# A change to a kernel

A Trainium2 kernel in raw Bass. Each change is traced through the code before it is run; then its result is given, and at the end why.

## The inputs

From the reference program:

~~~python
D_MODEL = 1024
BATCH = 1
SEQ = 256
DEPTH = 1
FOURIER_GROUPS = 4
FOURIER_GROUP_DIM = 128
D_FOURIER = FOURIER_GROUPS * FOURIER_GROUP_DIM
D_CONV = D_MODEL
CONV_WIDTH = 3
N_BRANCHES = 2
D_IN_PROJ = D_FOURIER + 3 * D_CONV + N_BRANCHES * D_MODEL
N_EXPERTS = 16
EC_CAPACITY = 2
D_EXPERT = 2048
N_MOD = 6
RMS_EPS = 1e-6
HEAD_DIM = 64
NSA_HEADS = 8
NSA_KV_GROUPS = 2
NSA_HPG = NSA_HEADS // NSA_KV_GROUPS
NSA_WIDTH = NSA_HEADS * HEAD_DIM
NSA_KV_WIDTH = NSA_KV_GROUPS * HEAD_DIM
CMP_LEN = 32
CMP_STRIDE = 16
CMP_HIDDEN = 2 * HEAD_DIM
SLC_BLOCK = 64
SLC_TOPN = 16
WINDOW = 512
MOBA_HEADS = 8
MOBA_WIDTH = MOBA_HEADS * HEAD_DIM
MOBA_BLOCK = 256
MOBA_TOPK = 3
TOTAL_HEADS = NSA_HEADS + MOBA_HEADS
Q_CHUNK = 32
COL_WIDTHS = (NSA_WIDTH, 6 * NSA_KV_WIDTH, 3 * NSA_HEADS, NSA_WIDTH, 3 * MOBA_WIDTH, MOBA_WIDTH, 2 * D_MODEL)
IN_COLS = NSA_WIDTH + 6 * NSA_KV_WIDTH + 3 * NSA_HEADS + NSA_WIDTH + 3 * MOBA_WIDTH + MOBA_WIDTH + 2 * D_MODEL
DEPTH_3 = 2
def setup_inputs(seed=0):
    out = dict(first_inputs(seed))
    for name, value in second_inputs(seed + 1).items():
        if name != "x":
            out[name + "_2"] = value
    for name, value in third_inputs(seed + 2).items():
        if name != "x":
            out[name + "_3"] = value
    return out
def setup_inputs(seed=0):
    import zlib
    import numpy as np
    out = dict(_drawn_inputs(seed))
    spreads = {}
    factors = {'g_norm_mix': 3.807,
     'b_gate': 8.0,
     'g_norm_moe': 5.534,
     'b_router': 8.0,
     'cmp_pe_k_2': 8.0,
     'na_rpb_3': 6.211,
     'diff_lambda_3': 6.296,
     'diff_subln_3': 2.78,
     'mla_q_norm_3': 8.0,
     'mla_kv_norm_3': 8.0}
    for name, (base, spread) in spreads.items():
        noise = np.random.default_rng([zlib.crc32(name.encode()), seed]).standard_normal(out[name].shape)
        drawn = base * np.exp(spread * noise) if base else spread * noise
        out[name] = __import__('jax').numpy.asarray(drawn.astype(out[name].dtype))
    for name, factor in factors.items():
        out[name] = (out[name] * factor).astype(out[name].dtype)
    return out
~~~

## The kernel

This version passes the check below. Parts that the changes do not touch are left out, as marked.

~~~python
import math
from contextlib import ExitStack
import numpy as np
import concourse.bass as bass
from concourse import mybir
ALU = mybir.AluOpType
ACT = mybir.ActivationFunctionType
AX_X = mybir.AxisListType.X
F32 = mybir.dt.float32
F32R = mybir.dt.float32r
P = 128
T = 256
TT = T // P
D = 1024
# ... lines 15 to 22 left out
BIG = 1e30
NHEAD = 16
HD = 64
NCMP = (T - 32) // 16 + 1
DFF = ((8 * D + 3 * 256 - 1) // (3 * 256)) * 256
FT = DFF // P
LAYERS = 2
# ... lines 30 to 32 left out
GRID_W, NA_ROWS, NA_COLS = 64, 8, 16
NA_SPAN = T // GRID_W
REL = 2 * T
NAREL = 2 * GRID_W
# ... lines 37 to 43 left out
def build_constants():
# ... lines 45 to 58 left out
    c["nawin"] = np.tile(np.where(out, BIG, 0.0), (2, NA_SPAN))
# ... lines 60 to 67 left out
    mult = sum(((np.abs(rel) <= w // 2) & (rel % d == 0)).astype(np.int64) for w, d in NDIL)
    add = np.zeros((P, REL))
# ... lines 70 to 72 left out
    at, pos = {}, 0
    for n in names:
        at[n] = (pos, c[n].shape[1])
# ... lines 76 to 83 left out
    return kept, at, dft, np.concatenate([tri, slots], axis=1).astype(np.float32), \
        np.concatenate([hot, add], axis=1).astype(np.float32)
def slope(i):
    return float(np.float32(2.0 ** (-8.0 * (i + 1) / NHEAD)))
def names(prefix, n):
    return [f"{prefix}{i}" for i in range(n)]
PIECES = (names("ada", 12) + names("n1_", 4) + names("uf", 2) + names("dfta", 4) + names("dftb", 2)
# ... lines 91 to 98 stand in the diff
LP = (names("n4_", 4) + ["qa0", "ka0", "va0", "qb0", "kb0", "vb0", "qc0", "kc0", "vc0", "cq", "ckv", "kr", "cqT", "ckvT"]
      + names("uq", 2) + names("ukv", 2) + names("qm", 2) + names("km", 2) + names("mix", 4) + names("wo3_", 4)
      + names("n5_", 4) + names("gu", 22) + names("down", 4))
# ... lines 102 to 118 left out
NJ3 = len(JOBS3)
# ... lines 120 to 163 left out
CH3 += [(f"dn{i}", L3AT[f"dn{i // 2}"], 2, D, 0, D, 2 * D * (i % 2), f"dn{i}") for i in range(11)]
assert len(CH3) % 2 == 0
C1AT, C2AT, C3AT = ({c[0]: i for i, c in enumerate(ch)} for ch in (CH1, CH2, CH3))
# ... lines 167 to 173 stand in the diff
for _i, _n in enumerate(_tail):
    PLAN2.append(("piece", _n))
    PLAN2 += [("job", j) for j in range(len(JOBS2) * _i // len(_tail), len(JOBS2) * (_i + 1) // len(_tail))]
def program(nc, a, cst_at, out):
    with ExitStack() as ctx:
        def sb(name, cols, parts=P):
            return ctx.enter_context(nc.sbuf_tensor(name, [parts, cols], F32))[:, :]
        def sem(name):
            return ctx.enter_context(nc.semaphore(name))
        def dram(name, shape):
            return nc.dram_tensor(name, shape, F32, kind="Internal").ap()
        def twice(name, cols):
            with nc.sbuf_tensor(name, [P, cols], F32) as t:
                t = t[:, :]
            return t, ctx.enter_context(nc.sbuf_tensor(name + "_r", [P, cols], F32R))[:, :]
        ring, ring_r = twice("ring", RINGM * SLOT)
        x = sb("x", TT * D).rearrange("p (t d) -> p t d", t=TT)
        xR = ctx.enter_context(nc.sbuf_tensor("xR", [P, 2 * KT * T], F32R))[:, :].rearrange("p (c k t) -> p c k t", c=2, k=KT)
# ... lines 192 to 197 left out
        psum = ctx.enter_context(nc.psum_tensor("psum", [P, 8, 512], F32))[:, :, :]
        def K(name):
            o, n = cst_at[name]
            return cst[:, o:o + n]
        def R(at, kt, c=2):
            return arena_r[:, at:at + c * kt * T].rearrange("p (c k t) -> p c k t", c=c, k=kt)
        ident, ones = K("ident"), K("ones")
# ... lines 205 to 270 left out
        zA = p2(D).rearrange("p (t n) -> p t n", t=TT)
        p2.at = 3 * D
# ... lines 273 to 278 left out
        hk = p2(64).rearrange("p (c n) -> p c n", c=2)
        kcT = p2(32)
        vcn = p2(2 * HD).rearrange("p (g n) -> p g n", g=2)
        vs = p2(TT * P).rearrange("p (t n) -> p t n", t=TT)
        vw = p2(TT * P).rearrange("p (t n) -> p t n", t=TT)
# ... lines 284 to 291 left out
        mBT = p2(KT * T).rearrange("p (k t) -> p k t", k=KT)
        xn3 = mAT.rearrange("p k t -> p (k t)").rearrange("p (t d) -> p t d", t=TT)
# ... lines 294 to 301 stand in the diff
        p3.at = 3 * D
        qk = p3(12 * T).rearrange("p (k t) -> p k t", k=12)
        mixR = R(3 * D, KT)
# ... lines 305 to 315 left out
        mix = p3(TT * D).rearrange("p (t d) -> p t d", t=TT)
        rp_ = mt2[:, 0:512]
        rp = rp_.rearrange("p (c t h n) -> p c t h n", c=4, t=TT, h=4)
        hsq = rp_.rearrange("p (t h n) -> p t h n", t=TT, h=4)
        rk = mt2[:, 512:512 + 4 * TT * 16].rearrange("p (c t n) -> p c t n", c=4, t=TT)
        pbuf3 = p3(2 * T).rearrange("p (b n) -> p b n", b=2)
        act_end = 3 * D + 2 * FT * T
        assert p3.at <= act_end
# ... lines 324 to 332 stand in the diff
            _p[0] += n
            assert _p[0] <= 512
            return stat[:, _p[0] - n:_p[0]]
        neghalf = small(2)
        mod = small(48)
        Am, Bm, Af, Bf = small(8), small(8), small(8), small(8)
# ... lines 339 to 345 stand in the diff
        subg = small(LAYERS * HD).rearrange("p (l n) -> p l n", l=LAYERS)
        hstat = small(16)
# ... lines 348 to 354 stand in the diff
        na_rep = dram("na_rep", (LAYERS * 4 * 7, GRID_W * NAREL))
        w_ready = [sem(f"w_ready{i}") for i in range(RING)]
# ... lines 357 to 385 left out
        w3_dn = sem("w3_dn")
        n3_sq, n3_ms, n3_rstd, n3_xn = (sem(n) for n in ("n3_sq", "n3_ms", "n3_rstd", "n3_xn"))
# ... lines 388 to 394 stand in the diff
        y_out = sem("y_out")
        act_done = sem("act_done")
        k_s, k_min, k_exp, k_t, k_p, k_o, k_done = (sem(n) for n in ("k_s", "k_min", "k_exp", "k_t", "k_p", "k_o", "k_done"))
        in_post = sem("in_post")
        kb_done, gn_done, m_done, y_done, x4_done = (sem(n) for n in ("kb_done", "gn_done", "m_done", "y_done", "x4_done"))
        j_s, j_min, j_exp, j_t, j_p, j_o, j_done = (sem(n) for n in ("j_s", "j_min", "j_exp", "j_t", "j_p", "j_o", "j_done"))
# ... lines 401 to 405 left out
        def chunk(blk, c):
            _, n, kt, width, c0, cols, at, _ = (CH1, CH2, CH3)[blk][c]
            lo = (n % RING) * SLOT + at
            w, low = (t[:, lo:lo + kt * width].rearrange("p (k c) -> p k c", k=kt)[:, :, c0:c0 + cols]
                      for t in (ring, ring_r))
            h0 = RING * SLOT + (c % 2) * 2048
            high = ring_r[:, h0:h0 + kt * cols].rearrange("p (k c) -> p k c", k=kt)
# ... lines 413 to 426 left out
        def bank_free(eng, i, l=None):
            if i >= 4:
                if l is None:
                    eng.wait_ge(g_free[i % 4], i // 4)
# ... lines 431 to 437 stand in the diff
                    eng.wait_ge(g3_free[i % 4], l * (LPN // 4) + (i // 4 + 1))
        def G(i):
            return psum[:, i % 4, :]
# ... lines 441 to 454 left out
            def ahead(self, c):
                n = len((CH1, CH2, CH3)[self.blk])
                while self.next <= min(c + 2, n - 1):
                    self.split(self.next)
                    self.next += 1
        class High(Splitter):
            def split(self, c):
# ... lines 462 to 471 left out
                w, high, _ = chunk(blk, c)
                for k in halves(blk, c):
                    nc.scalar.copy(high[:, k, :], w[:, k, :]).then_inc(c_high[blk], 1)
        class Low(Splitter):
            def split(self, c):
                blk, l = self.blk, self.l
                w, high, low = chunk(blk, c)
                base = 0 if l is None else l * (2 * len(CH3))
                for i, k in enumerate(halves(blk, c)):
                    self.eng.wait_ge(c_high[blk], base + (2 * c + i + 1))
                    nc.vector.tensor_tensor(low[:, k, :], w[:, k, :], high[:, k, :].bitcast(F32),
                                            ALU.subtract).then_inc(c_low[blk], 1)
        def job3(j, l):
            kind, h, c, t = JOBS3[j]
            qs = slice(t * P, t * P + P)
            if kind == "mla":
                return dict(q=qmT[0:96, h, qs], k=kmT[0:96, h, :], widths=[P] * TT, bias=None,
                            v=[vd[:, i, h * HD:h * HD + HD] for i in range(TT)],
                            out=mix[:, t, 768 + h * HD:832 + h * HD], coef=None, first=True)
            b = ("na", "diff", "dil").index(kind)
            lo, n = (HD * (h % 2), HD) if kind != "diff" else (HD * (h % 2) + 32 * c, 32)
            bias = nab[:, h, t, :] if kind == "na" else t5b[:, h + 4 * (kind == "dil"), t, :]
            return dict(q=qk[lo:lo + n, 4 * b + h // 2, qs], k=qk[lo:lo + n, 4 * b + 2 + h // 2, :], widths=[P] * TT,
                        bias=bias, v=[v3[:, b, i, h * HD:h * HD + HD] for i in range(TT)],
                        out=mix[:, t, 256 * b + h * HD:256 * b + h * HD + HD],
                        coef=lamneg[:, bass.ds(l, 1)] if c else None, first=c == 0)
        def job2(j):
            br, h, t = JOBS2[j]
            lo = HD * (h % 2)
            g = h // 4
            qs = slice(t * P, t * P + P)
            part_ = slice(lo, lo + HD)
            out_ = (oB if br == "moba" else oA)[:, t, h * HD:h * HD + HD]
            dist = K("dist")[:, 0:P] if t == 0 else K("dist")[:, P:P + T]
            nk = P * (t + 1)
            if br == "cmp":
                return dict(q=qaT[part_, h // 2, qs], k=kcT[part_, g * NCMP:(g + 1) * NCMP], widths=[NCMP],
                            dist=K("cmpdist")[:, 16 * t:16 * t + NCMP], slope=slope(2 * h),
                            v=[vcn[0:NCMP, g, :]], out=out_, coef=gn[:, t, h:h + 1], first=True)
            if br == "moba":
                return dict(q=qbT[part_, h // 2, qs], k=kbT[part_, h // 2, 0:nk], widths=[P] * (t + 1), dist=dist,
                            slope=slope(2 * h + 1), v=[vbn[:, i, h * HD:h * HD + HD] for i in range(t + 1)],
                            out=out_, coef=None, first=True)
            kk, vv, i = (ksT, vs, 1) if br == "slc" else (kwT, vw, 2)
            return dict(q=qaT[part_, h // 2, qs], k=kk[part_, g, 0:nk], widths=[P] * (t + 1), dist=dist,
                        slope=slope(2 * h), v=[vv[:, u, g * HD:g * HD + HD] for u in range(t + 1)],
                        out=out_, coef=gn[:, t, 8 * i + h:8 * i + h + 1], first=False)
# ... lines 519 to 673 left out
        def _(pool):
# ... lines 675 to 678 left out
            nc.gpsimd.memset(halfs, -0.5).then_inc(consts_set, 1)
            def rstd_of(k):
                pool.wait_ge(n_sq, 2 * k + 2)
                nc.gpsimd.tensor_scalar(rstd, ssq, 1.0 / D, EPS, ALU.mult, ALU.add).then_inc(n_ms, 1)
# ... lines 683 to 685 left out
                nc.gpsimd.tensor_tensor(rstd, rstd, neghalf, ALU.pow).then_inc(n_rstd, 1)
# ... lines 687 to 697 left out
            pool.dma_start(na_rep.rearrange("r (q n) -> r q n", q=GRID_W),
                           na_row.unsqueeze(1).broadcast_to([56, GRID_W, NAREL])).then_inc(rel_na, 16)
            pool.wait_ge(rel_st, 16)
            pool.dma_start(t5_rep[:, 0:P * REL].rearrange("r (q n) -> r q n", q=P),
                           t5_row.unsqueeze(1).broadcast_to([8, P, REL])).then_inc(rel_rep, 16)
# ... lines 703 to 707 left out
            nc.gpsimd.memset(acc.rearrange("p t d -> p (t d)"), 0.0).then_inc(e_acc, 1)
            rstd_of(2)
# ... lines 710 to 741 stand in the diff
                for t in range(TT):
                    nc.scalar.activation(xn[:, t, :], src[:, t, :], ACT.Square,
                                         accum_out=ssq[:, t:t + 1]).then_inc(sq, 1)
            act.wait_ge(v_cols, 1)
            act.wait_ge(consts_set, 2)
            nc.scalar.activation(csil[:, :, 0:1], vec1[:, 64:72].unsqueeze(2), ACT.Silu).then_inc(c_act, 1)
# ... lines 748 to 750 left out
            nc.scalar.activation(lamexp, lamsum, ACT.Exp).then_inc(lam_e, 1)
            for u in range(12):
# ... lines 753 to 756 left out
                nc.scalar.copy(part[:, u % 2, :], G(i)).then_inc(g_free[i % 4], 1)
            high = High(act, 0)
# ... lines 759 to 765 left out
            for g in range(4):
                i = AT[f"dfta{g}"]
                piece(act, i)
                nc.scalar.copy(Bcs[:, g, :], G(i)).then_inc(g_free[i % 4], 1)
# ... lines 770 to 778 left out
            for b, (nm, dstT) in enumerate((("ga", gaT), ("gb", gbT))):
                for h in range(4):
# ... lines 781 to 783 left out
                    for m in range(2):
                        k = 2 * h + m
                        o = nc.scalar.activation(dstT[:, k, :], G(i)[:, m * T:m * T + T], ACT.Sigmoid,
                                                 bias=vec1[:, 96 + 8 * b + k:97 + 8 * b + k])
# ... lines 788 to 795 left out
            for h in range(4):
                i = AT[f"h2n{h}"]
                piece(act, i)
                nc.scalar.copy(h2n[:, h // 2, 512 * (h % 2):512 * (h % 2) + 512], G(i)).then_inc(g_free[i % 4], 1)
# ... lines 800 to 803 left out
            with act.Fori(0, NE) as e:
                act.wait_ge(e_unit, e * UPE + 4)
                nc.scalar.activation(sil, psum[:, 0, :], ACT.Silu).then_inc(e_sil, 1)
                act.wait_ge(e_hTp, e + 1)
                nc.scalar.copy(hT.rearrange("p s n -> p (s n)"), psum[:, 3, :]).then_inc(e_hT, 1)
                act.wait_ge(e_unit, e * UPE + UPE)
                nc.scalar.copy(ysb, psum[:, 2, 0:T]).then_inc(e_y, 1)
# ... lines 811 to 814 left out
            high = High(act, 1)
            high.ahead(-1)
            def take(name, d, func=ACT.Copy, scale=1.0, src=None, l=None):
                i = AT[name] if l is None else LAT[name]
                piece(act, i, l)
                src = G(i) if src is None else src(G(i))
                free = g_free if l is None else g3_free
                return nc.scalar.activation(d, src, func, scale=scale).then_inc(free[i % 4], 1)
            def two(g):
# ... lines 824 to 829 left out
            high.ahead(C2AT["ksvs"])
            take("vs", vs, src=lambda g: two(g[:, 0:2 * P]))
            high.ahead(C2AT["kwvw"])
# ... lines 833 to 849 stand in the diff
                act.wait_ge(turned, base + (j + 1))
                if j >= 2:
                    act.wait_ge(used, base + (j - 1))
                w = J["widths"]
                d = pbuf[0:w[0], b, 0:len(w) * P]
# ... lines 855 to 869 stand in the diff
                elif n[:2] == "kb":
                    take(n, kbT[:, 2 * h:2 * h + 2, :], src=two)
                elif n[:2] == "vb":
# ... lines 873 to 879 stand in the diff
                        high.ahead(C2AT[f"{nm}{h}"])
            for h in range(4):
                high.ahead(C2AT[f"wo2_{h}"])
# ... lines 883 to 885 left out
            Q = {"qa0": (0, -SC), "ka0": (2, 1.0), "qb0": (4, -((HD // 2) ** -0.5)), "kb0": (6, 1.0), "qc0": (8, -SC),
                 "kc0": (10, 1.0)}
            with act.Fori(0, LAYERS) as l:
                act.wait_ge(x4_done, l + 1)
                squares(mix, sq=n3_sq)
                high = High(act, 2, l)
# ... lines 892 to 900 stand in the diff
                        high.ahead(C3AT[c])
                    if n in Q:
                        at, sc = Q[n]
# ... lines 904 to 910 left out
                    elif n == "kr":
                        take(n, krn, src=lambda g: two(g[:, 0:64]), l=l)
                        nc.scalar.drain()
                        for t in range(TT):
                            nc.scalar.activation(cqT[:, t, :], cqn[:, t, :], ACT.Square,
                                                 accum_out=hstat[:, t:t + 1]).then_inc(h_sq, 1)
                            nc.scalar.activation(ckvT[:, 0, t * P:t * P + P], ckvn[:, t, :], ACT.Square,
                                                 accum_out=hstat[:, 2 + t:3 + t]).then_inc(h_sq, 1)
# ... lines 919 to 922 left out
                    elif n[:3] == "ukv":
# ... lines 924 to 928 left out
                        nc.scalar.copy(vd[:, t, :].rearrange("p (h n) -> p h n", h=4),
                                       g[:, :, 1, :]).then_inc(g3_free[i % 4], 1)
# ... lines 931 to 937 stand in the diff
                squares(mix, sq=n3_sq)
                for i in range(11):
# ... lines 940 to 946 left out
            act.wait_ge(x4_done, LAYERS + 1)
            squares(mix, sq=n3_sq)
        @block.tensor
        def _(pe):
            def mm(o, l, r, s=True, e=True):
                return nc.tensor.matmul(o, l, r, start=s, stop=e)
# ... lines 953 to 981 left out
            def rows3(i, blk, name, xs, l=None, c0=0, width=256):
                wh, wl = split_ready(blk, name, l)
                kt = wh.shape[1]
                bank_free(pe, i, l)
                for t in range(TT):
                    ts = slice(t * P, t * P + P)
                    o = product(G(i)[:, t * width:(t + 1) * width],
                                [((xs[0][:, k, ts], xs[1][:, k, ts]),
                                  (wh[:, k, c0:c0 + width], wl[:, k, c0:c0 + width]), k == 0, k == kt - 1)
                                 for k in range(kt)])
                return ready(o, l)
# ... lines 993 to 1165 left out
            cols3(AT["kc"], 1, "kc", xs)
            cols3(AT["ks"], 1, "ksvs", xs, ms=1)
            rows3(AT["vs"], 1, "ksvs", xs, c0=P, width=P)
# ... lines 1169 to 1174 stand in the diff
            pe.wait_ge(kb_done, 1)
            for c in range(2):
                w = W(U2AT["w1"], 16, P, 2048 * c)
# ... lines 1178 to 1183 stand in the diff
            w = slot(U2AT["kvwg"])[:, KT * 280:KT * 280 + 3 * HD]
            mm(G(i)[:, 0:2 * NCMP], w[:, 0:P], hk[:, 0, 0:2 * NCMP]).then_inc(g_ready, 1)
            i = AT["vcn"]
# ... lines 1187 to 1189 left out
            o.then_inc(g_ready, 1)
            def scores(j, J, s_, m_, base=0):
# ... lines 1192 to 1204 stand in the diff
                pe.wait_ge(p_, base + (j + 1))
                if j >= 1:
                    pe.wait_ge(d_, base + j)
                n = len(J["widths"])
                for i, w in enumerate(J["widths"]):
                    o = mm(psum[:, 7, 0:HD], pbuf[0:w, j % 2, i * P:i * P + P], J["v"][i], i == 0, i == n - 1)
                o.then_inc(o_, 1)
            NJ = len(JOBS2)
            taken(pe, *[AT[n] for n in ("qa0", "qa1", "ks", "kw", "vs", "vw", "kcT", "vcn")])
            for kind, n in PLAN2:
                if kind == "job":
# ... lines 1216 to 1230 stand in the diff
                bank_free(pe, i)
                src = (oA, oB)[h // 2]
# ... lines 1233 to 1246 left out
            with pe.Fori(0, LAYERS) as l:
                def unit3(n):
                    pe.wait_ge(w3_ready[n % RING], landed3(n, l))
                def W3(n, kt, c, at=0):
                    return slot(n)[:, at:at + kt * c].rearrange("p (k c) -> p k c", k=kt)
# ... lines 1252 to 1258 stand in the diff
                    if kind == "job":
                        br = JOBS3[n][0]
                        if br not in done:
                            done.add(br)
                            need = {"na": ("qa0", "ka0", "va0"), "diff": ("qb0", "kb0", "vb0"),
# ... lines 1264 to 1273 stand in the diff
                        (rows3 if n[0] == "v" or n == "cq" else cols3)(i, 2, n, xs, l)
                    elif n == "ckv":
# ... lines 1276 to 1299 left out
                    else:
                        pe.wait_ge(rope_q if n[0] == "q" else rope_k, l + 1)
                        bank_free(pe, i, l)
                        for m in range(2):
                            for t in range(TT):
# ... lines 1305 to 1313 stand in the diff
                for h in range(4):
                    rows3(LAT[f"wo3_{h}"], 2, f"wo3_{h}", (mixR[:, 0], mixR[:, 1]), l)
# ... lines 1316 to 1336 left out
        def _(dve):
            v = nc.vector
            xs = (xR[:, 0], xR[:, 1])
# ... lines 1340 to 1535 left out
            v.tensor_tensor(x, x, acc, ALU.add).then_inc(x2_done, 1)
# ... lines 1537 to 1541 left out
            low = Low(dve, 1)
# ... lines 1543 to 1570 left out
            doubled("ks", ksT)
            low.ahead(C2AT["ksvs"])
# ... lines 1573 to 1602 stand in the diff
                if J["coef"] is not None:
                    v.tensor_tensor(jrec[:, b:b + 1], jrec[:, b:b + 1], J["coef"], ALU.mult)
                    v.drain()
                dve.wait_ge(o_, base + (j + 1))
                if J["first"]:
                    v.tensor_scalar(J["out"], psum[:, 7, 0:HD], jrec[:, b:b + 1], None, ALU.mult).then_inc(d_, 1)
                else:
                    v.scalar_tensor_tensor(J["out"], psum[:, 7, 0:HD], jrec[:, b:b + 1], J["out"],
# ... lines 1611 to 1622 stand in the diff
            v.tensor_tensor(oA, oA, zA, ALU.mult)
            v.tensor_tensor(oB, oB, zB, ALU.mult).then_inc(y_done, 1)
# ... lines 1625 to 1628 left out
            for q in range(2):
                for nm, gate in (("wa", mAT), ("wb", mBT)):
                    for h in (2 * q, 2 * q + 1):
# ... lines 1632 to 1637 left out
                        if nm == "wb":
# ... lines 1639 to 1642 left out
                            parts(temp(h), xs, slice(2 * h, 2 * h + 2)).then_inc(m_done, 1)
# ... lines 1644 to 1646 left out
            dve.wait_ge(n_rstd, 5)
            for t in range(TT):
# ... lines 1649 to 1654 stand in the diff
                v.drain()
                v.tensor_copy(Am, vec2[:, bass.ds(l * KT + 8, KT)])
# ... lines 1657 to 1660 left out
                def normed3(need):
                    dve.wait_ge(n3_rstd, need)
                    for t in range(TT):
                        o = v.tensor_scalar(mix[:, t, :], x[:, t, :], rstd[:, t:t + 1], None, ALU.mult)
                    o.then_inc(n3_xn, 1)
# ... lines 1666 to 1684 stand in the diff
                        low.ahead(C3AT[c])
                    if n == "kr":
                        dve.wait_ge(h_rstd, l + 1)
# ... lines 1688 to 1701 left out
                    elif n == "uq1":
# ... lines 1703 to 1710 left out
                        v.tensor_tensor(x2, rp[:, 2, :, :, :], rp[:, 3, :, :, :], ALU.add).then_inc(rope_q, 1)
                    elif n == "ukv1":
# ... lines 1713 to 1715 left out
                            v.tensor_tensor(rk[:, c, :, :], u, f, ALU.mult)
                        v.drain()
# ... lines 1718 to 1737 stand in the diff
                    parts(pair(G(i)), (mixR[:, 0], mixR[:, 1]), slice(2 * h, 2 * h + 2)).then_inc(g3_free[i % 4], 1)
                for h in range(4):
# ... lines 1740 to 1743 left out
                    v.tensor_tensor(x[:, :, c], G(i).rearrange("p (t n) -> p t n", t=TT), x[:, :, c],
                                    ALU.add).then_inc(g3_free[i % 4], 1)
                    v.drain().then_inc(xm_done, 1)
                normed3(l * 2 + 2)
                modulated(LAT["n5_0"], Af, None, l)
                for i in range(11):
# ... lines 1750 to 1754 left out
                    v.tensor_tensor(temp(i), pair(G(n)), pair(silu[i % 2]), ALU.mult).then_inc(g3_free[n % 4], 1)
# ... lines 1756 to 1759 left out
                for q in range(4):
                    i = LAT[f"down{q}"]
                    piece(dve, i, l)
                    xs = x[:, q // 2, 512 * (q % 2):512 * (q % 2) + 512]
                    v.tensor_tensor(xs, G(i), xs, ALU.add).then_inc(g3_free[i % 4], 1)
                v.drain().then_inc(x4_done, 1)
            dve.wait_ge(in_fin, 16)
            dve.wait_ge(n3_rstd, LAYERS * 2 + 1)
            for t in range(TT):
                v.scalar_tensor_tensor(x[:, t, :], x[:, t, :], rstd[:, t:t + 1], gbc, ALU.mult, ALU.mult).then_inc(y_out, 1)
# ... lines 1770 to 1782 left out
    arrays.update(c_kept=kept, c_dft=dft, c_moe=moe, c_rel=rel)
# ... lines 1784 to 1789 left out
~~~

## The check

Each version is built for the chip and then run in the instruction-level simulator with its race detector on. The run must end, and the outputs must be finite and agree with the reference within bounds. A version can fail by a data race, a semaphore race, a deadlock, NaN or inf, wrong values, a read of memory that it has not written, or a refusal by the build. The simulator fills memory that was never written with NaN and refuses most reads of bytes that still belong to an earlier tile. The race detector takes semaphore waits and drains, with what follows from them, as order. Queue order serves between TensorE's matmuls and transposes, except in the row-tile case below; on another engine it does not order a compute instruction's write after an earlier compute instruction's read, whatever the distance. It also counts as data races, when nothing orders them, two engines on one PSUM bank and 32-partition quadrant, reads included; two matmuls from different row tiles of one tiling mode into one bank and quadrant; and two Pool instructions in which different Q7 cores both read or both write the same 16 partitions, the cores being counted from each operand's start partition. A wait on an engine's compute instruction covers its earlier compute instructions. Most reads of SBUF or PSUM bytes last written under another tensor's name are refused, padding included.

## Change 1, to the kernel above

~~~diff
--- before.py
+++ after.py
@@ -91,8 +91,8 @@
           + names("v", 4) + names("b", 4) + names("c", 4) + names("ga", 4) + names("gb", 4)
           + names("wf", 4) + names("wc", 4) + names("wo", 4) + names("n2_", 4) + names("h2n", 4)
           + ["rt", "pt", "mk", "pos"]
-          + names("n3_", 4) + names("qa", 2) + ["kc", "ks", "vs", "kw", "vw", "gnsa", "hk", "kcT", "vcn"]
-          + names("za", 2) + names("qb", 2) + names("kb", 2) + names("vb", 2) + names("zb", 2)
+          + names("n3_", 4) + names("qa", 2) + ["kc", "ks", "vs", "kw", "vw", "gnsa", "za0", "hk", "za1", "kcT", "vcn"]
+          + names("qb", 2) + names("kb", 2) + names("vb", 2) + names("zb", 2)
           + names("mA", 4) + names("mB", 4) + names("yt", 4)
           + ["wa0", "wa1", "wb0", "wb1", "wa2", "wa3", "wb2", "wb3"] + names("wo2_", 4))
 AT = {n: i for i, n in enumerate(PIECES)}
@@ -167,7 +167,7 @@
 NSA_JOBS = [(br, h, t) for h in range(8) for t in range(TT) for br in ("cmp", "slc", "win")]
 MOBA_JOBS = [("moba", h, t) for h in range(8) for t in range(TT)]
 JOBS2 = NSA_JOBS + MOBA_JOBS
-_tail = (names("za", 2) + names("qb", 2) + names("kb", 2) + names("vb", 2) + names("zb", 2) + names("mA", 4)
+_tail = (names("qb", 2) + names("kb", 2) + names("vb", 2) + names("zb", 2) + names("mA", 4)
          + names("mB", 4))
 PLAN2 = []
 NJ2 = len(JOBS2)
@@ -294,8 +294,7 @@
         mixn = mBT.rearrange("p k t -> p (k t)").rearrange("p (t d) -> p t d", t=TT)
         yjunk = arena[:, 3 * D:5 * D].rearrange("p (t d) -> p t d", t=TT)
         pj = Place(p2.at)
-        sbuf = pj(2 * T).rearrange("p (b n) -> p b n", b=2)
-        ebuf = pj(2 * T).rearrange("p (b n) -> p b n", b=2)
+        sbuf = pj(4 * T).rearrange("p (b n) -> p b n", b=4)
         pbuf = pj(2 * T).rearrange("p (b n) -> p b n", b=2)
         p3 = Place(0)
         nab = p3(8 * T).rearrange("p (h t n) -> p h t n", h=4, t=TT)
@@ -324,9 +323,8 @@
         p3.at = act_end
         t5b = p3(8 * TT * T).rearrange("p (h t n) -> p h t n", h=8, t=TT)
         pj.at = p3.at
-        sbuf3 = pj(2 * T).rearrange("p (b n) -> p b n", b=2)
-        ebuf3 = pj(2 * T).rearrange("p (b n) -> p b n", b=2)
-        silu = [b.rearrange("p b n -> p (b n)") for b in (sbuf3, ebuf3)]
+        sbuf3 = pj(4 * T).rearrange("p (b n) -> p b n", b=4)
+        silu = [sbuf3[:, 2 * b:2 * b + 2, :].rearrange("p b n -> p (b n)") for b in range(2)]
         st = Place(0)
         st.at = 0
         def small(n, _p=[0]):
@@ -339,7 +337,7 @@
         ssq, rstd = small(2), small(2)
         rmax, rsum, rrec = small(2), small(2), small(2)
         negmax = small(2)
-        jmin, jsum, jrec = small(2), small(2), small(2)
+        jmin, jsum, jrec = small(4), small(4), small(4)
         lamneg = small(LAYERS)
         lamsum = small(4)
         lamexp = small(4)
@@ -348,7 +346,7 @@
         hrstd = small(8)
         halfs = small(8)
         subl = small(HD)
-        spare = small(NJ3 + 5)
+        spare = small(NJ3)
         t5_row = dram("t5_row", (8, REL))
         t5_rep = dram("t5_rep", (8, (P + 1) * REL))
         na_row = dram("na_row", (LAYERS * 4 * 7, NAREL))
@@ -388,7 +386,7 @@
         h_sq, h_rstd, h_ms = sem("h_sq"), sem("h_rstd"), sem("h_ms")
         d_sq, d_rstd, d_ms = sem("d_sq"), sem("d_rstd"), sem("d_ms")
         lat_n, rope_q, rope_k, mix_done = (sem(n) for n in ("lat_n", "rope_q", "rope_k", "mix_done"))
-        xm_done, nab_done = sem("xm_done"), sem("nab_done")
+        xm_done = sem("xm_done")
         in_t5, in_na, in_fin, in_lam = sem("in_t5"), sem("in_na"), sem("in_fin"), sem("in_lam")
         in_rel, rel_st, rel_rep, rel_na = sem("in_rel"), sem("rel_st"), sem("rel_rep"), sem("rel_na")
         lam_s, lam_e = sem("lam_s"), sem("lam_e")
@@ -431,7 +429,7 @@
                 else:
                     eng.wait_ge(g3_free[i % 4], l * (LPN // 4) + i // 4)
         def taken(eng, *idx, l=None):
-            for i in idx:
+            for i in sorted({i % 4: i for i in sorted(idx)}.values()):
                 if l is None:
                     eng.wait_ge(g_free[i % 4], i // 4 + 1)
                 else:
@@ -710,32 +708,36 @@
             pool.wait_ge(x3_done, 1)
             pool.dma_start(gbc, a["norm_post_2"].partition_broadcast(P).squeeze(1)).then_inc(in_post, 16)
             rstd_of(3)
+            def bias_loads(l):
+                for h in range(4):
+                    for t in range(TT):
+                        for r in range(2):
+                            row = l * 28 + (h * 7 + 3 - 2 * t - r)
+                            src = na_rep[row:row + 4, GRID_W - 1:GRID_W - 1 + GRID_W * (NAREL - 1)]
+                            src = src.rearrange("r (q w) -> q r w", w=NAREL - 1)[:, :, 0:GRID_W]
+                            pool.dma_start(nab[GRID_W * r:GRID_W * r + GRID_W, h, t, :].rearrange("p (r n) -> p r n", r=4),
+                                           src).then_inc(in_na, 16)
+            pool.wait_ge(y_done, 1)
+            bias_loads(0)
             rstd_of(4)
-            def roots(at_, dst_, src, widths, sq, ms, need, at):
+            def roots(dst_, src, widths, sq, ms, need, at):
                 pool.wait_ge(sq, need)
-                nc.gpsimd.tensor_tensor(spare[:, NJ3 + at_:NJ3 + at_ + 1], halfs[:, 0:1], halfs[:, 0:1], ALU.mult)
                 for lo, hi, w in widths:
                     o = nc.gpsimd.tensor_scalar(dst_[:, lo:hi], src[:, lo:hi], 1.0 / w, EPS, ALU.mult, ALU.add)
                     o.then_inc(ms, 1)
                 pool.wait_ge(ms, at)
                 n = widths[-1][1]
                 return nc.gpsimd.tensor_tensor(dst_[:, 0:n], dst_[:, 0:n], halfs[:, 0:n], ALU.pow)
-            with pool.Fori(0, LAYERS) as l:
-                pool.wait_ge(x4_done, l + 1)
-                for h in range(4):
-                    for t in range(TT):
-                        for r in range(2):
-                            qr = 2 * t + r
-                            src = na_rep[bass.ds(l * 28 + (h * 7 + 3 - qr), 4), GRID_W - 1:GRID_W - 1 + GRID_W * (NAREL - 1)]
-                            src = src.rearrange("r (q w) -> q r w", w=NAREL - 1)[:, :, 0:GRID_W]
-                            pool.dma_start(nab[GRID_W * r:GRID_W * r + GRID_W, h, t, :].rearrange("p (r n) -> p r n", r=4),
-                                           src).then_inc(in_na, 16)
-                roots(0, rstd, ssq, [(0, 2, D)], n3_sq, n3_ms, l * 4 + 2, l * 2 + 1).then_inc(n3_rstd, 1)
-                roots(1, hrstd, hstat, [(0, 2, 256), (2, 4, P)], h_sq, h_ms, l * 4 + 4, l * 2 + 2).then_inc(h_rstd, 1)
-                roots(2, hrstd, hstat, [(0, 8, HD)], d_sq, d_ms, l + 1, l + 1).then_inc(d_rstd, 1)
-                roots(3, rstd, ssq, [(0, 2, D)], n3_sq, n3_ms, l * 4 + 4, l * 2 + 2).then_inc(n3_rstd, 1)
+            for l in range(LAYERS):
+                roots(rstd, ssq, [(0, 2, D)], n3_sq, n3_ms, l * 4 + 2, l * 2 + 1).then_inc(n3_rstd, 1)
+                roots(hrstd, hstat, [(0, 2, 256), (2, 4, P)], h_sq, h_ms, l * 4 + 4, l * 2 + 2).then_inc(h_rstd, 1)
+                if l + 1 < LAYERS:
+                    pool.wait_ge(k_done, l * NJ3 + 8)
+                    bias_loads(l + 1)
+                roots(hrstd, hstat, [(0, 8, HD)], d_sq, d_ms, l + 1, l + 1).then_inc(d_rstd, 1)
+                roots(rstd, ssq, [(0, 2, D)], n3_sq, n3_ms, l * 4 + 4, l * 2 + 2).then_inc(n3_rstd, 1)
             pool.dma_start(gbc, a["final_norm_3"].unsqueeze(0).partition_broadcast(P).squeeze(1)).then_inc(in_fin, 16)
-            roots(4, rstd, ssq, [(0, 2, D)], n3_sq, n3_ms, LAYERS * 4 + 2, LAYERS * 2 + 1).then_inc(n3_rstd, 1)
+            roots(rstd, ssq, [(0, 2, D)], n3_sq, n3_ms, LAYERS * 4 + 2, LAYERS * 2 + 1).then_inc(n3_rstd, 1)
         @block.scalar
         def _(act):
             def squares(xn, src=x, sq=n_sq):
@@ -833,17 +835,18 @@
             take("vw", vw, src=lambda g: two(g[:, 0:2 * P]))
             high.ahead(C2AT["gnsa"])
             take("gnsa", gn, ACT.Sigmoid, src=lambda g: two(g[:, 0:48]))
+            high.ahead(C2AT["za0"])
+            take("za0", zA[:, :, 0:256], ACT.Silu, src=two)
             take("hk", hk[:, :, 0:2 * NCMP], ACT.Silu, src=lambda g: two(g[:, 0:64])[:, :, 0:2 * NCMP])
+            high.ahead(C2AT["za1"])
+            take("za1", zA[:, :, 256:512], ACT.Silu, src=two)
             take("kcT", kcT[:, 0:2 * NCMP], src=lambda g: g[:, 0:2 * NCMP])
             take("vcn", vcn[0:NCMP, :, :], src=lambda g: two(g[0:NCMP, 0:2 * HD]))
-            def exp_of(j, J, mins, exps, turned, ended, base=0, sbuf=sbuf, ebuf=ebuf):
-                b = j % 2
+            def exp_of(j, J, mins, exps, base=0, sbuf=sbuf):
+                b = j % 4
                 act.wait_ge(mins, base + (j + 1))
                 nk = sum(J["widths"])
-                if j >= 2:
-                    act.wait_ge(turned, base + (j - 1))
-                    act.wait_ge(ended, base + (j - 1))
-                nc.scalar.activation(ebuf[:, b, 0:nk], sbuf[:, b, 0:nk], ACT.Exp, bias=jmin[:, b:b + 1], scale=-1.0,
+                nc.scalar.activation(sbuf[:, b, 0:nk], sbuf[:, b, 0:nk], ACT.Exp, bias=jmin[:, b:b + 1], scale=-1.0,
                                      accum_out=jsum[:, b:b + 1]).then_inc(exps, 1)
             def probs_of(j, J, turned, used, probs, base=0, pbuf=pbuf):
                 b = j % 2
@@ -855,15 +858,13 @@
                 nc.scalar.copy(d, psum[0:w[0], 6, 0:len(w) * P]).then_inc(probs, 1)
             for kind, n in PLAN2:
                 if kind == "job":
-                    exp_of(n, job2(n), j_min, j_exp, j_t, j_done)
-                    if n >= 1:
-                        probs_of(n - 1, job2(n - 1), j_t, j_o, j_p)
+                    if n >= 2:
+                        probs_of(n - 2, job2(n - 2), j_t, j_o, j_p)
+                    exp_of(n, job2(n), j_min, j_exp)
                     continue
                 h = int(n[-1])
                 high.ahead(C2AT[n])
-                if n[:2] == "za":
-                    take(n, zA[:, :, 256 * h:256 * h + 256], ACT.Silu, src=two)
-                elif n[:2] == "zb":
+                if n[:2] == "zb":
                     take(n, zB[:, :, 256 * h:256 * h + 256], ACT.Silu, src=two)
                 elif n[:2] == "qb":
                     take(n, qbT[:, 2 * h:2 * h + 2, :], scale=-SC, src=two)
@@ -873,7 +874,8 @@
                     take(n, vbn[:, :, 256 * h:256 * h + 256], src=two)
                 else:
                     take(n, (mAT if n[1] == "A" else mBT)[:, 2 * h:2 * h + 2, :], ACT.Sigmoid, src=two)
-            probs_of(len(JOBS2) - 1, job2(len(JOBS2) - 1), j_t, j_o, j_p)
+            for j in (NJ2 - 2, NJ2 - 1):
+                probs_of(j, job2(j), j_t, j_o, j_p)
             for q in range(2):
                 for nm in ("wa", "wb"):
                     for h in (2 * q, 2 * q + 1):
@@ -892,9 +894,9 @@
                 high.ahead(-1)
                 for kind, n in PLAN3:
                     if kind == "job":
-                        exp_of(n, job3(n, l), k_min, k_exp, k_t, k_done, l * NJ3, sbuf3, ebuf3)
-                        if n >= 1:
-                            probs_of(n - 1, job3(n - 1, l), k_t, k_o, k_p, l * NJ3, pbuf3)
+                        if n >= 2:
+                            probs_of(n - 2, job3(n - 2, l), k_t, k_o, k_p, l * NJ3, pbuf3)
+                        exp_of(n, job3(n, l), k_min, k_exp, l * NJ3, sbuf3)
                         continue
                     c = "ckvkr" if n == "kr" else n
                     if c in C3AT:
@@ -931,7 +933,8 @@
                     elif n[:2] in ("qm", "km"):
                         h = 2 * int(n[-1])
                         take(n, (qmT if n[0] == "q" else kmT)[0:96, h:h + 2, :], src=lambda g: two(g[0:96, :]), l=l)
-                probs_of(NJ3 - 1, job3(NJ3 - 1, l), k_t, k_o, k_p, l * NJ3, pbuf3)
+                for j in (NJ3 - 2, NJ3 - 1):
+                    probs_of(j, job3(j, l), k_t, k_o, k_p, l * NJ3, pbuf3)
                 for h in range(4):
                     high.ahead(C3AT[f"wo3_{h}"])
                 act.wait_ge(xm_done, l * 4 + 4)
@@ -1169,6 +1172,7 @@
             cols3(AT["kw"], 1, "kwvw", xs, ms=1)
             rows3(AT["vw"], 1, "kwvw", xs, c0=P, width=P)
             rows3(AT["gnsa"], 1, "gnsa", xs, width=24)
+            rows3(AT["za0"], 1, "za0", xs)
             unit2(U2AT["w1"])
             i = AT["hk"]
             bank_free(pe, i)
@@ -1178,6 +1182,7 @@
                 for l in range(16):
                     o = mm(G(i)[:, 32 * c:32 * c + 2 * NCMP], w[:, l, :], kb2[:, c, l, 0:2 * NCMP], l == 0, l == 15)
             o.then_inc(g_ready, 1)
+            rows3(AT["za1"], 1, "za1", xs)
             taken(pe, AT["hk"])
             i = AT["kcT"]
             bank_free(pe, i)
@@ -1192,13 +1197,14 @@
                 if j >= 2:
                     pe.wait_ge(m_, base + (j - 1))
                 mm(psum[:, 4 + j % 2, 0:sum(J["widths"])], J["q"], J["k"]).then_inc(s_, 1)
-            def turn(j, J, x_, p_, t_, base=0, ebuf=ebuf):
+            def turn(j, J, x_, p_, t_, base=0, sbuf=sbuf):
                 pe.wait_ge(x_, base + (j + 1))
                 if j >= 1:
                     pe.wait_ge(p_, base + j)
                 at = 0
                 for i, w in enumerate(J["widths"]):
-                    o = nc.tensor.transpose(psum[0:w, 6, i * P:i * P + P], ebuf[:, j % 2, at:at + w], ident)
+                    c = i * P
+                    o = nc.tensor.transpose(psum[0:w, 6, c:c + P], sbuf[:, j % 4, at:at + w], ident)
                     at += w
                 o.then_inc(t_, 1)
             def values(j, J, p_, d_, o_, base=0, pbuf=pbuf):
@@ -1216,15 +1222,16 @@
                     if n == len(NSA_JOBS):
                         taken(pe, *[AT[m] for m in ("qb0", "qb1", "kb0", "kb1", "vb0", "vb1")])
                     scores(n, job2(n), j_s, j_min)
-                    if n >= 1:
-                        turn(n - 1, job2(n - 1), j_exp, j_p, j_t)
                     if n >= 2:
-                        values(n - 2, job2(n - 2), j_p, j_done, j_o)
+                        turn(n - 2, job2(n - 2), j_exp, j_p, j_t)
+                    if n >= 3:
+                        values(n - 3, job2(n - 3), j_p, j_done, j_o)
                     continue
                 (cols3 if n[0] in "mqk" else rows3)(AT[n], 1, n, xs)
-            turn(NJ - 1, job2(NJ - 1), j_exp, j_p, j_t)
             for j in (NJ - 2, NJ - 1):
-                values(j, job2(j), j_p, j_done, j_o)
+                turn(j, job2(j), j_exp, j_p, j_t)
+                values(j - 1, job2(j - 1), j_p, j_done, j_o)
+            values(NJ - 1, job2(NJ - 1), j_p, j_done, j_o)
             pe.wait_ge(y_done, 1)
             for h in range(4):
                 i = AT[f"yt{h}"]
@@ -1252,7 +1259,6 @@
                 pe.wait_ge(n3_xn, l * 2 + 1)
                 turn_x(LAT["n4_0"], mix, l)
                 taken(pe, *range(4), l=l)
-                pe.wait_ge(nab_done, l + 1)
                 win = ["qa0", "ka0", "va0", "qb0", "kb0", "vb0", "qc0", "kc0", "vc0", "cq"]
                 done = set()
                 for kind, n in PLAN3:
@@ -1264,10 +1270,10 @@
                                     "dil": ("qc0", "kc0", "vc0"), "mla": ("qm0", "qm1", "km0", "km1", "ukv0", "ukv1")}[br]
                             taken(pe, *[LAT[m] for m in need], l=l)
                         scores(n, job3(n, l), k_s, k_min, l * NJ3)
-                        if n >= 1:
-                            turn(n - 1, job3(n - 1, l), k_exp, k_p, k_t, l * NJ3, ebuf3)
                         if n >= 2:
-                            values(n - 2, job3(n - 2, l), k_p, k_done, k_o, l * NJ3, pbuf3)
+                            turn(n - 2, job3(n - 2, l), k_exp, k_p, k_t, l * NJ3, sbuf3)
+                        if n >= 3:
+                            values(n - 3, job3(n - 3, l), k_p, k_done, k_o, l * NJ3, pbuf3)
                         continue
                     i = LAT[n]
                     if n in win:
@@ -1305,9 +1311,10 @@
                                 src = (qdn if n[0] == "q" else kcat)[:, t, 2 * int(n[-1]) + m, :]
                                 o = nc.tensor.transpose(G(i)[0:96, m * T + t * P:m * T + t * P + P], src, ident)
                         ready(o, l)
-                turn(NJ3 - 1, job3(NJ3 - 1, l), k_exp, k_p, k_t, l * NJ3, ebuf3)
                 for j in (NJ3 - 2, NJ3 - 1):
-                    values(j, job3(j, l), k_p, k_done, k_o, l * NJ3, pbuf3)
+                    turn(j, job3(j, l), k_exp, k_p, k_t, l * NJ3, sbuf3)
+                    values(j - 1, job3(j - 1, l), k_p, k_done, k_o, l * NJ3, pbuf3)
+                values(NJ3 - 1, job3(NJ3 - 1, l), k_p, k_done, k_o, l * NJ3, pbuf3)
                 pe.wait_ge(mix_done, l + 1)
                 turn_x(LAT["mix0"], mix, l)
                 taken(pe, *[LAT[f"mix{h}"] for h in range(4)], l=l)
@@ -1573,30 +1580,32 @@
             doubled("kw", kwT)
             low.ahead(C2AT["kwvw"])
             low.ahead(C2AT["gnsa"])
+            low.ahead(C2AT["za0"])
+            low.ahead(C2AT["za1"])
             taken(dve, AT["gnsa"])
             for t in range(TT):
                 o = v.tensor_scalar(gn[:, t, 0:8], gn[:, t, 0:8], K("cmpvalid")[:, t:t + 1], None, ALU.mult)
             v.drain()
-            def least(j, J, s_, x_, m_, base=0, sbuf=sbuf):
-                b = j % 2
+            def least(j, J, s_, t_, m_, base=0, sbuf=sbuf):
+                b = j % 4
                 nk = sum(J["widths"])
+                scored = psum[:, 4 + j % 2, 0:nk]
                 dve.wait_ge(s_, base + (j + 1))
-                if j >= 2:
-                    dve.wait_ge(x_, base + (j - 1))
+                if j >= 4:
+                    dve.wait_ge(t_, base + (j - 3))
                 if "dist" in J:
-                    v.scalar_tensor_tensor(sbuf[:, b, 0:nk], J["dist"], J["slope"], psum[:, 4 + b, 0:nk],
-                                           ALU.mult, ALU.add)
+                    v.scalar_tensor_tensor(sbuf[:, b, 0:nk], J["dist"], J["slope"], scored, ALU.mult, ALU.add)
                     v.drain()
                     v.tensor_reduce(jmin[:, b:b + 1], sbuf[:, b, 0:nk], AX_X, ALU.min).then_inc(m_, 1)
                 elif J["bias"] is None:
-                    v.tensor_copy(sbuf[:, b, 0:nk], psum[:, 4 + b, 0:nk])
-                    v.tensor_reduce(jmin[:, b:b + 1], psum[:, 4 + b, 0:nk], AX_X, ALU.min).then_inc(m_, 1)
+                    v.tensor_copy(sbuf[:, b, 0:nk], scored)
+                    v.tensor_reduce(jmin[:, b:b + 1], scored, AX_X, ALU.min).then_inc(m_, 1)
                 else:
                     v.memset(spare[:, j:j + 1], 0.0)
-                    v.tensor_tensor_reduce(sbuf[:, b, 0:nk], psum[:, 4 + b, 0:nk], J["bias"], 1.0, 3e38,
+                    v.tensor_tensor_reduce(sbuf[:, b, 0:nk], scored, J["bias"], 1.0, 3e38,
                                            ALU.add, ALU.min, jmin[:, b:b + 1]).then_inc(m_, 1)
             def finish(j, J, x_, o_, d_, base=0):
-                b = j % 2
+                b = j % 4
                 dve.wait_ge(x_, base + (j + 1))
                 v.reciprocal(jrec[:, b:b + 1], jsum[:, b:b + 1])
                 v.drain()
@@ -1611,12 +1620,12 @@
                                            ALU.mult, ALU.add).then_inc(d_, 1)
             for kind, n in PLAN2:
                 if kind == "job":
-                    least(n, job2(n), j_s, j_exp, j_min)
-                    if n >= 2:
-                        finish(n - 2, job2(n - 2), j_exp, j_o, j_done)
+                    least(n, job2(n), j_s, j_t, j_min)
+                    if n >= 3:
+                        finish(n - 3, job2(n - 3), j_exp, j_o, j_done)
                 else:
                     low.ahead(C2AT[n])
-            for j in (NJ2 - 2, NJ2 - 1):
+            for j in range(NJ2 - 3, NJ2):
                 finish(j, job2(j), j_exp, j_o, j_done)
             v.drain()
             taken(dve, *[AT[m] for m in ("za0", "za1", "zb0", "zb1")])
@@ -1649,6 +1658,25 @@
                 v.scalar_tensor_tensor(mixn[:, t, :], mixn[:, t, :], rstd[:, t:t + 1], gbc, ALU.mult, ALU.mult)
             v.drain()
             v.tensor_tensor(x, x, mixn, ALU.add).then_inc(x4_done, 1)
+            def biases(l):
+                dve.wait_ge(in_na, l * (16 * 16) + 16 * 16)
+                for h in range(4):
+                    for t in range(TT):
+                        v.scalar_tensor_tensor(nab[:, h, t, :], nab[:, h, t, :], -1.0, K("nawin"), ALU.mult, ALU.add)
+                v.drain()
+            mb = mix[:, :, 256:512].rearrange("p t (h n) -> p t h n", h=4)
+            def head_squares():
+                v.drain()
+                v.tensor_tensor(hsq, mb, mb, ALU.mult)
+                v.drain()
+                v.tensor_reduce(hstat[:, 0:8], hsq.rearrange("p t h n -> p (t h) n"), AX_X, ALU.add).then_inc(d_sq, 1)
+            def head_norms(l):
+                dve.wait_ge(d_rstd, l + 1)
+                hr = hrstd.rearrange("p (t h) -> p t h", t=TT).unsqueeze(3).broadcast_to([P, TT, 4, HD])
+                v.tensor_tensor(mb, mb, hr, ALU.mult)
+                v.drain()
+                for t in range(TT):
+                    v.tensor_tensor(mb[:, t, :, :], mb[:, t, :, :], subl.unsqueeze(1).broadcast_to([P, 4, HD]), ALU.mult)
             cos = K("cos").rearrange("p (t n) -> p t n", t=TT)
             sin = K("sin").rearrange("p (t n) -> p t n", t=TT)
             with dve.Fori(0, LAYERS) as l:
@@ -1666,19 +1694,20 @@
                 normed3(l * 2 + 1)
                 low = Low(dve, 2, l)
                 low.ahead(-1)
-                dve.wait_ge(in_na, l * (16 * 16) + 16 * 16)
-                for h in range(4):
-                    for t in range(TT):
-                        o = v.scalar_tensor_tensor(nab[:, h, t, :], nab[:, h, t, :], -1.0, K("nawin"), ALU.mult, ALU.add)
-                o.then_inc(nab_done, 1)
                 modulated(LAT["n4_0"], Am, None, l)
                 for kind, n in PLAN3:
                     if kind == "job":
                         if n == 8:
                             dve.wait_ge(in_t5, 16 * 16)
-                        least(n, job3(n, l), k_s, k_exp, k_min, l * NJ3, sbuf3)
-                        if n >= 2:
-                            finish(n - 2, job3(n - 2, l), k_exp, k_o, k_done, l * NJ3)
+                        if n == 0:
+                            biases(l)
+                        least(n, job3(n, l), k_s, k_t, k_min, l * NJ3, sbuf3)
+                        if n >= 3:
+                            finish(n - 3, job3(n - 3, l), k_exp, k_o, k_done, l * NJ3)
+                        if n == 33:
+                            head_squares()
+                        elif n == 36:
+                            head_norms(l)
                         continue
                     c = "ckvkr" if n == "kr" else n
                     if c in C3AT:
@@ -1718,20 +1747,9 @@
                         wide = [rk[:, c, :, :].unsqueeze(2).broadcast_to([P, TT, 4, 16]) for c in range(4)]
                         v.tensor_tensor(kcat[:, :, :, 64:80], wide[0], wide[1], ALU.subtract)
                         v.tensor_tensor(kcat[:, :, :, 80:96], wide[2], wide[3], ALU.add).then_inc(rope_k, 1)
-                for j in (NJ3 - 2, NJ3 - 1):
+                for j in range(NJ3 - 3, NJ3):
                     finish(j, job3(j, l), k_exp, k_o, k_done, l * NJ3)
-                v.drain()
-                mb = mix[:, :, 256:512].rearrange("p t (h n) -> p t h n", h=4)
-                v.tensor_tensor(hsq, mb, mb, ALU.mult)
-                v.drain()
-                v.tensor_reduce(hstat[:, 0:8], hsq.rearrange("p t h n -> p (t h) n"), AX_X, ALU.add).then_inc(d_sq, 1)
-                dve.wait_ge(d_rstd, l + 1)
-                hr = hrstd.rearrange("p (t h) -> p t h", t=TT).unsqueeze(3).broadcast_to([P, TT, 4, HD])
-                v.tensor_tensor(mb, mb, hr, ALU.mult)
-                v.drain()
-                for t in range(TT):
-                    o = v.tensor_tensor(mb[:, t, :, :], mb[:, t, :, :], subl.unsqueeze(1).broadcast_to([P, 4, HD]), ALU.mult)
-                o.then_inc(mix_done, 1)
+                v.drain().then_inc(mix_done, 1)
                 for h in range(4):
                     i = LAT[f"mix{h}"]
                     piece(dve, i, l)
~~~

### Trace

**Step 1. The hunks.**
- PIECES, `_tail`: za0 and za1 move around `hk`; bank `i % 4` shifts for hk, kcT, vcn.
- `sbuf`/`ebuf` and `sbuf3`/`ebuf3` merge into four slots of T, same total; `silu[b]` is slots 2b, 2b+1.
- `jmin, jsum, jrec` go from 2 to 4 columns, `spare` loses 5; `nab_done` is removed.
- `taken` keeps the largest index per bank.
- Pool: `bias_loads(0)` after `y_done`; Python loop replaces `Fori`; `bias_loads(l+1)` after `k_done >= l*NJ3+8`; the `spare` write and the `x4_done` wait leave.
- ACT: za takes added; `exp_of` in place on slot `j % 4`, without the `turned` and `ended` waits; `probs_of(n-2)` precedes `exp_of(n)`.
- PE: two `rows3`; `turn(n-2)` from `sbuf`, `values(n-3)`; new tails; `nab_done` wait removed.
- DVE: `low.ahead` for za; `least` waits on `t_`; `finish(n-3)`; `biases` at job 0, `head_squares` at 33, `head_norms` at 36; `mix_done` on a drain.

**Step 2. Space and `taken`.** `stat` changes by +6 −5 = +1 column; the arena is unchanged. Each `g_free[b]` only rises, so the largest index per bank implies the smaller ones.

**Step 3. Job pipeline, deadlock?** Trip n: PE runs scores(n), turn(n-2), values(n-3); ACT probs(n-2), exp(n); DVE least(n), finish(n-3).
- n=2: scores(2) needs min≥1; turn(0) needs exp≥1, given in ACT trip 0; probs(0) needs t≥1.
- n=5: scores(5) needs min≥4 (least(3)); turn(3) needs exp≥4 and p≥3 (probs(2), ACT trip 4, needing t≥3 from PE trip 4 and o≥1 from PE trip 3); values(2) needs p≥3, done≥2 (finish(1), DVE trip 4, needing o≥2 from PE trip 4). least(5) needs t≥2.
- Tail: turn(NJ-2), values(NJ-3), turn(NJ-1), values(NJ-2), values(NJ-1); ACT gives probs(NJ-2), probs(NJ-1); DVE finishes NJ-3..NJ-1. Each job gets every stage once.
Every wait points to an earlier trip or an earlier line. With a piece between jobs n and n+1, ACT reaches `take` after probs(n-2) and exp(n), both fed by PE trip n, and DVE reaches `low.ahead` after finish(n-3), fed by values(n-3). No cycle forms.

**Step 4. Slot reuse.**
- `sbuf[j%4]`: least(j) waits `t_ >= base+j-3`, that is turn(j-4), which waited exp(j-4). This also frees `jmin[j%4]`.
- `jsum[j%4]`: exp(j) overwrites what finish(j-4) read. finish(j-4) is in DVE trip j-1, before least(j); exp(j) waits `mins >= base+j+1`, and a wait on a compute instruction covers the engine's earlier compute instructions.
- `jrec[j%4]`: finish(j) writes after finish(j-4) read it; the drains of finish(j-3) lie between.
- Banks 4/5: scores(j) waits min(j-2). Bank 6: turn(j) waits p≥j, probs(j-1). Bank 7: values(j) waits done≥j. `pbuf[j%2]`: probs(j) waits o≥j-1.
- j<4 in layer 1: the slots double as `silu`, whose reads by DVE precede the `x4_done` drain.
The in-place Exp uses identical input and output patterns. All closed.

**Step 5. za pieces.** The old order after gnsa was hk, kcT, vcn, za0, za1 on PE and ACT; the new PE order gnsa, za0, hk, za1, kcT, vcn equals the ACT takes and PIECES. DVE `low.ahead(za1)` precedes `taken(dve, gnsa)`; ACT `high.ahead(za0)` already splits two chunks ahead. `rows3(za0)` now precedes the use of unit `w1`: a ring cycle is possible if the za unit's slot is freed by `w1` or `kvwg` readers. The unit tables and `split_ready` are left out.

**Step 6. `bias_loads(0)`.** `nab` is at `Place(0)`, and the `p2` buffers placed before `p2.at = 3*D` (zA among them) may share it. The wait moves from `x4_done >= 1` to `y_done >= 1`. `y_done` comes on `v.tensor_tensor(oB, oB, zB, ...)`, covering the zA read before it and all finishes. After it PE reads `oA`, `oB` for yt; their placement is left out. `nab = p3(8*T)` is 2048 columns; its view `p h t n` with h=4, t=2 gives n=256. It ends below 3·D = 3072. Whether oA/oB lie in columns 0–2047 is not printed; `zA = p2(D)` stands directly before the jump to 3·D.
In Pool order the wait sits between `rstd_of(3)` and `rstd_of(4)`; `y_done` needs nothing of Pool past `rstd_of(3)`. `rel_na` has no wait in the printed lines in either version; a Pool wait that covers the `na_rep` DMA would be in 703–707, ahead of this point.

**Step 7. `bias_loads(1)`.** Readers of `nab` in layer 0 are `biases(0)` and least of the "na" jobs: 4 heads × 2 tiles = 8 jobs, numbers 0–7 by `if n == 8: dve.wait_ge(in_t5, ...)`. `k_done >= 8` is finish(7), after least(10) on DVE, so the reads are covered. Semaphore `in_na`: DVE waits 256 in `biases(0)`, before `k_done`, so the second 16 DMAs cannot fill that count; 512 needs all 32. Deadlock? Pool reaches this wait after `h_rstd`, and jobs 0–7 need nothing later from Pool. Does the FFN activation overwrite `nab` before layer 1? It spans 3·D to `act_end`, above it. Rows: l=1, h=3, t=r=0 gives 28+21+3 = 52, 52:56 of 56; lowest row 0. `biases` ends in a drain before least(0), and only DVE reads `nab`, so the PE wait is dispensable.

**Step 8. `roots` without the `spare` write.** Is the write to `dst_` ordered after earlier accesses? `hrstd` at the `d_sq` call: the Pool `pow` raised `h_rstd`, DVE waited for it at "kr", then raised `d_sq`, provided "kr" precedes job 33. `rstd`: `n3_sq` follows `x4_done` or `xm_done`, which follow DVE's wait on the previous `n3_rstd`. First trip: `x4_done` follows `n_rstd >= 5`. All three tiles are [128, n], each core on its own partitions. The loop is now unrolled, so no back edge is involved.

**Step 9. Head norm at 33 and 36.** Jobs: na 8, diff 16 (8–23), dil 8, mla 8, total 40, so 36 < NJ3. At n=33 finish(30) is done, diff outputs are complete and drained. `hsq` aliases `rp`, last read by DVE at `uq1`, with a drain first; PE needs qm/km before mla job 32, so `uq1` comes earlier, and "kr" earlier still. `hstat[:, 0:4]` was read by Pool before `h_rstd`, and `hrstd` by DVE before `d_sq`. `head_norms` touches `mix[256:512]`, while mla finishes write 768 onward. Pool gives `d_rstd` after issuing 16 DMAs, without dependence on later jobs. `subl` is set in left-out lines. The closing drain raises `mix_done` once per layer.

**Step 10. Weighing.** The printed lines show no fault. The riskiest new access is the early DMA into `nab`, closed for zA and the job readers by `pool.wait_ge(y_done, 1)` and in layer 1 by `pool.wait_ge(k_done, l * NJ3 + 8)`; the placement of oA/oB and the weight-ring order for za0 stay unseen. A data race is the main remaining risk, a ring deadlock the next. The version is expected to pass.

Verdict before the run: it passes the check (chance of passing: 62 in 100).

### Result

The version passed the check.

## Why change 1 passed

A near version failed with a data race:

~~~text
PsumBankConflict: PSUM bank conflict (core 0): Activation READ(psum) and the earlier PE WRITE(psum) both use PSUM bank 6, partitions 0-31, and nothing orders them: the earlier instruction is PE instruction #4824 and engine Activation is only synchronized with PE instructions through #4822.
Prior Instruction I-4834 :  PE Matmult wait:S[j_exp]>=2 out=[dt.float32@psum_set+3328:[[4096, 128], [1, 128]]] in=[dt.float32@cst_set:[[994, 128], [1, 128]], dt.float32@arena_set+18448:[[19728, 128], [1, 128]]] start_tensor_calc=True stop_tensor_calc=True is_transpose=True tile_size=(128, 128) tile_position=(0, 0)  update:S[j_t]++1
[cut]
~~~

From that version to this one (the hunks that bear on the fault; 3 others are left out):

~~~diff
--- before.py
+++ after.py
@@ -856,5 +856,5 @@
                 w = J["widths"]
                 d = pbuf[0:w[0], b, 0:len(w) * P]
-                nc.scalar.copy(d, psum[0:w[0], 6, b * T:b * T + len(w) * P]).then_inc(probs, 1)
+                nc.scalar.copy(d, psum[0:w[0], 6, 0:len(w) * P]).then_inc(probs, 1)
             for kind, n in PLAN2:
                 if kind == "job":
@@ -1200,9 +1200,9 @@
             def turn(j, J, x_, p_, t_, base=0, sbuf=sbuf):
                 pe.wait_ge(x_, base + (j + 1))
-                if j >= 2:
-                    pe.wait_ge(p_, base + (j - 1))
+                if j >= 1:
+                    pe.wait_ge(p_, base + j)
                 at = 0
                 for i, w in enumerate(J["widths"]):
-                    c = T * (j % 2) + i * P
+                    c = i * P
                     o = nc.tensor.transpose(psum[0:w, 6, c:c + P], sbuf[:, j % 4, at:at + w], ident)
                     at += w
~~~

The deeper job pipeline holds because bank 6 stays with one engine at a time. `turn(j)` waits `pe.wait_ge(p_, base + j)`, the copy `probs_of(j-1)`, before it transposes. `probs_of(j)` waits `act.wait_ge(turned, base + (j + 1))` before it reads.

The near version split bank 6 into column halves, `c = T * (j % 2) + i * P`, and relaxed the wait to `if j >= 2: pe.wait_ge(p_, base + (j - 1))`. The message's I-4834 waits `j_exp>=2` and writes at `+3328` = 6·512 + 256, so it is `turn(1)`, which had no `p_` wait there.

The Activation read is not printed. The only printed ScalarE read of bank 6 is the copy in `probs_of`, and `probs_of(1)` and later wait for `turn(1)`. That leaves `probs_of(0)`, ordered only after `turn(0)`. Job 0 is "cmp" with `NCMP` = 15 partitions, which fits "partitions 0-31".

The deciding rule is in the message and in the Trainium skill, PSUM — Partial Sum Buffer: two engines on one bank and 32-partition quadrant collide even at different columns. That page reports status 1004 and wrong data for the reader on trn2. The wait that prevents this also stands in the kernel before the change, and the change kept it. A chip run of either version: not run.

The trace in hindsight. The forecast was right. Step 4 decided it: "Bank 6: turn(j) waits p≥j, probs(j-1)" is the wait that the near version relaxed. Step 10 ranked the `nab` DMA above it as the risk.

Step 7's "jobs 0–7 need nothing later from Pool" is too narrow, since finish(7) follows least(10).

Steps 5 and 6 rested on left-out lines (unit tables, placement of `oA`/`oB`). Steps 7–9 inferred the job numbering and the place of "kr" from unprinted `JOBS3` and `PLAN3`. The pass settles, for the simulator only, the ring-order doubt for za0 and the possible overlap of `nab` with `oA`/`oB`.

To carry over. When a software pipeline across TensorE and ScalarE or VectorE is deepened, check for each PSUM bank that the next write waits for the previous read of that bank and quadrant. Alternating column halves of one bank does not act as a double buffer.
